# A change to a kernel

A Trainium2 kernel in Tile. Each change is traced through the code before it is run; then its result is given, and at the end why.

## The inputs

From the reference program:

~~~python
D_MODEL = 2048
BATCH = 1
SEQ = 256
DEPTH = 2
DEC_BATCH = 1
DEC_SEQ = 32
PAST_LEN = 256
CHUNK = 64
Q_BLOCK = 128
N_MIXERS = 2
N_RG = (DEPTH + 1) // 2
N_ATTN = DEPTH // 2
D_RNN = D_MODEL
RG_BLOCKS = 16
RG_BLK = D_RNN // RG_BLOCKS
RG_CONV_W = 4
RG_C = 8.0
N_HEADS = 8
HEAD_DIM = D_MODEL // (2 * N_HEADS)
D_ATT = 2 * N_HEADS * HEAD_DIM
D_FF = 5632
FFN_CONV_W = 3
EPS = 1e-6
NEG_INF = -1e30
kernel_name = "hybrid_rglru_diffattn_convffn_stream_step"
_drawn_inputs = setup_inputs
def setup_inputs(seed: int = 0) -> dict:
    key = jax.random.key(seed)
    ks = jax.random.split(key, 32)
    f32 = jnp.float32
    nrm = lambda k, shape, s: jax.random.normal(k, shape, f32) * s
    u_lam = jax.random.uniform(ks[13], (N_RG, D_RNN), f32, minval=0.9, maxval=0.999)
    return {
        "x_prompt": nrm(ks[0], (BATCH, SEQ, D_MODEL), 1.0),
        "x_sample": nrm(ks[1], (DEC_BATCH, DEC_SEQ, D_MODEL), 1.0),
        "state_rglru_conv": nrm(ks[2], (N_RG, DEC_BATCH, RG_CONV_W - 1, D_RNN), 1.0),
        "state_rglru_h": nrm(ks[3], (N_RG, DEC_BATCH, D_RNN), 0.5),
        "cache_attn_k": nrm(ks[4], (N_ATTN, DEC_BATCH, PAST_LEN, 2 * N_HEADS, HEAD_DIM), 1.0),
        "cache_attn_v": nrm(ks[5], (N_ATTN, DEC_BATCH, PAST_LEN, N_HEADS, 2 * HEAD_DIM), 1.0),
        "state_ffn_conv": nrm(ks[6], (DEPTH, DEC_BATCH, FFN_CONV_W - 1, 2 * D_FF), 1.0),
        "rg_norm": 1.0 + nrm(ks[7], (N_RG, D_MODEL), 0.02),
        "rg_w_in": nrm(ks[8], (N_RG, D_MODEL, 2 * D_RNN), D_MODEL ** -0.5),
        "rg_conv_w": nrm(ks[9], (N_RG, RG_CONV_W, D_RNN), RG_CONV_W ** -0.5),
        "rg_conv_b": nrm(ks[10], (N_RG, D_RNN), 0.01),
        "rg_gate_w": nrm(ks[11], (N_RG, RG_BLOCKS, RG_BLK, 2 * RG_BLK), RG_BLK ** -0.5),
        "rg_gate_b": nrm(ks[12], (N_RG, RG_BLOCKS, 2 * RG_BLK), 0.01),
        "rg_log_lambda": jnp.log(u_lam) - jnp.log1p(-u_lam),
        "rg_w_out": nrm(ks[14], (N_RG, D_RNN, D_MODEL), D_RNN ** -0.5),
        "at_norm": 1.0 + nrm(ks[15], (N_ATTN, D_MODEL), 0.02),
        "at_w_qkv": nrm(ks[16], (N_ATTN, D_MODEL, 3 * D_ATT), D_MODEL ** -0.5),
        "at_lambda": nrm(ks[17], (N_ATTN, 4, HEAD_DIM), 0.1),
        "at_subln": 1.0 + nrm(ks[18], (N_ATTN, 2 * HEAD_DIM), 0.02),
        "at_w_out": nrm(ks[19], (N_ATTN, D_ATT, D_MODEL), D_ATT ** -0.5),
        "ffn_norm": 1.0 + nrm(ks[20], (DEPTH, D_MODEL), 0.02),
        "ffn_w_up": nrm(ks[21], (DEPTH, D_MODEL, 2 * D_FF), D_MODEL ** -0.5),
        "ffn_conv_w": nrm(ks[22], (DEPTH, FFN_CONV_W, 2 * D_FF), FFN_CONV_W ** -0.5),
        "ffn_conv_b": nrm(ks[23], (DEPTH, 2 * D_FF), 0.01),
        "ffn_w_down": nrm(ks[24], (DEPTH, D_FF, D_MODEL), D_FF ** -0.5),
        "final_norm": 1.0 + nrm(ks[25], (D_MODEL,), 0.02),
    }
def setup_inputs(seed=0):
    import zlib
    import numpy as np
    out = dict(_drawn_inputs(seed))
    spreads = {}
    factors = {'rg_gate_b': 8.0,
     'at_norm': 2.732,
     'at_subln': 5.736,
     'ffn_conv_b': 4.666,
     'final_norm': 2.722}
    for name, (base, spread) in spreads.items():
        noise = np.random.default_rng([zlib.crc32(name.encode()), seed]).standard_normal(out[name].shape)
        drawn = base * np.exp(spread * noise) if base else spread * noise
        out[name] = __import__('jax').numpy.asarray(drawn.astype(out[name].dtype))
    for name, factor in factors.items():
        out[name] = (out[name] * factor).astype(out[name].dtype)
    return out
~~~

## The kernel

This version passes the check below.

~~~python
import math
from contextlib import ExitStack
import numpy as np
import concourse.bacc as bacc
import concourse.bass as bass
import concourse.tile as tile
from concourse import bass_utils, mybir
from concourse.masks import make_identity
F32 = mybir.dt.float32
F32R = mybir.dt.float32r
I32 = mybir.dt.int32
AF = mybir.ActivationFunctionType
OP = mybir.AluOpType
AX = mybir.AxisListType
P = 128
D = 2048
NS, NP = 32, 256
T = NS + NP
KC = D // P
DFF = 5632
NF = DFF // P
HALF = NF // 2
NH = 8
EPS = 1e-6
NEG = -1e30
LAM0 = 0.8 - 0.6 * math.exp(-0.3 * 1)
SCALE = 128.0 ** -0.5
REC_W = 296
REC_N = 292
REC_P = 36
UP_W = 292
UP_N = 290
UP_P = 34
RG_COLS = {}
FF_COLS = {}
def _cols(table, parts):
    off = 0
    for name, n in parts:
        table[name] = (off, n)
        off += n
    return off
N_RG = _cols(RG_COLS, [("norm", KC), ("cw", 4 * KC), ("cb", KC), ("gb", 2 * KC), ("ll", KC),
                       ("h0", KC), ("hist", 3 * KC), ("an", KC), ("sub", 2), ("fin", KC)])
N_FF = _cols(FF_COLS, [("n0", KC), ("n1", KC)]
             + [(f"{k}{l}", n * 2 * NF) for l in range(2) for k, n in (("w", 3), ("b", 1), ("h", 2))])
class Stream:
    def __init__(self):
        self.units = []
        self.pending = []
        self.done = set()
        self.seq = 0
    def at(self, due, fn):
        self.pending.append((due, self.seq, fn))
        self.seq += 1
    def chain(self, base, *stages):
        if stages:
            lag, fn = stages[0]
            def run():
                fn()
                self.chain(base, *stages[1:])
            self.at(base + lag, run)
    def run_due(self, now):
        while True:
            ready = [e for e in self.pending if e[0] <= now]
            if not ready:
                return
            e = min(ready, key=lambda a: (a[0], a[1]))
            self.pending.remove(e)
            e[2]()
    def force(self, keys):
        while any(k not in self.done for k in keys):
            e = min(self.pending, key=lambda a: (a[0], a[1]))
            self.pending.remove(e)
            e[2]()
def trunk(ctx, tc, d, prefetch=5, ahead=3):
    nc = tc.nc
    S = Stream()
    const = ctx.enter_context(tc.tile_pool(name="const", bufs=1))
    main = ctx.enter_context(tc.tile_pool(name="main", bufs=1))
    wpool = ctx.enter_context(tc.tile_pool(name="wpool", bufs=4))
    com = ctx.enter_context(tc.tile_pool(name="com", bufs=2))
    pacc = ctx.enter_context(tc.tile_pool(name="pacc", bufs=4, space=bass.MemoryType.PSUM))
    psS = ctx.enter_context(tc.tile_pool(name="psS", bufs=1, space=bass.MemoryType.PSUM))
    psA = ctx.enter_context(tc.tile_pool(name="psA", bufs=2, space=bass.MemoryType.PSUM))
    xx = [main.tile([P, 2 * T], F32, tag=f"x{c}", name=f"x{c}") for c in range(KC // 2)]
    x = [xx[c // 2][:, (c % 2) * T:(c % 2 + 1) * T] for c in range(KC)]
    xh = [main.tile([P, T], F32R, tag=f"xh{c}", name=f"xh{c}") for c in range(KC)]
    xl = [main.tile([P, T], F32R, tag=f"xl{c}", name=f"xl{c}") for c in range(KC)]
    Hh = [main.tile([P, T], F32R, tag=f"Hh{c}", name=f"Hh{c}") for c in range(KC)]
    Hl = [main.tile([P, T], F32R, tag=f"Hl{c}", name=f"Hl{c}") for c in range(KC)]
    crg = const.tile([P, N_RG], F32, tag="crg", name="crg")
    cff = const.tile([P, N_FF], F32, tag="cff", name="cff")
    ones = const.tile([P, P], F32, tag="ones", name="ones")
    ident = const.tile([P, P], F32, tag="ident", name="ident")
    lam = const.tile([P, 4], F32, tag="lam", name="lam")
    spc = const.tile([P, 5, KC], F32, tag="spc", name="spc")
    subc = const.tile([P, 2], F32, tag="subc", name="subc")
    st_conv = const.tile([P, KC, 2, 3], F32, tag="st_conv", name="st_conv")
    st_h = const.tile([P, KC, 2], F32, tag="st_h", name="st_h")
    st_ff = const.tile([P, 2 * NF, 2, 2], F32, tag="st_ff", name="st_ff")
    def rg(name, i, n=1):
        o = RG_COLS[name][0] + i
        return crg[:, o:o + n]
    def ff(name, i, n=1):
        o = FF_COLS[name][0] + i
        return cff[:, o:o + n]
    def r32(t):
        return t.bitcast(F32)
    def split(hi, lo, src):
        nc.scalar.activation(hi, src, AF.Copy)
        nc.vector.tensor_sub(lo, src, r32(hi))
    def norm_hi(c, gcol):
        nc.scalar.activation(xh[c], x[c], AF.Copy, scale=gcol)
    def norm_lo(c, gcol, key):
        nc.vector.scalar_tensor_tensor(xl[c], x[c], gcol, r32(xh[c]), op0=OP.mult, op1=OP.subtract)
        S.done.add((key, c))
    acc_box = {}
    def norm_sq(c, odd=False):
        sq = com.tile([P, T], F32, tag="sq", name="sq", bufs=4)
        nc.scalar.activation(sq, x[c], AF.Square)
        if c == 0:
            acc_box["a"] = com.tile([P, T], F32, tag="ssq", name="ssq", bufs=1)
            nc.gpsimd.tensor_copy(acc_box["a"], sq)
        elif odd:
            if c == 1:
                acc_box["b"] = rgp.tile([P, T], F32, tag="t", name="ssq1", bufs=4)
                nc.vector.tensor_copy(acc_box["b"], sq)
            else:
                nc.vector.tensor_add(acc_box["b"], acc_box["b"], sq)
        elif c == KC - 1:
            acc_box["b"] = sq
        else:
            nc.gpsimd.tensor_add(acc_box["a"], acc_box["a"], sq)
    def rsqrt_steps(total, n, tag):
        v = com.tile([P, T], F32, tag="nv", name="nv", bufs=1)
        z = com.tile([P, T], F32, tag="nz", name="nz", bufs=1)
        y = com.tile([P, T], F32, tag=tag, name=tag, bufs=1)
        def guess():
            nc.vector.tensor_scalar(v, total, 1.0 / n, EPS, op0=OP.mult, op1=OP.add)
            nc.vector.tensor_scalar(y.bitcast(I32), v.bitcast(I32), -0.5, float(0x5F3759DF),
                                    op0=OP.mult, op1=OP.add)
        def cubic():
            nc.vector.tensor_mul(z, y, y)
            nc.vector.tensor_mul(z, z, v)
            nc.vector.scalar_tensor_tensor(z, z, -10.0 / 3.0, z, op0=OP.add, op1=OP.mult)
            nc.vector.scalar_tensor_tensor(y, z, 5.0, y, op0=OP.add, op1=OP.mult)
        def newton():
            nc.vector.tensor_mul(z, y, y)
            nc.vector.scalar_tensor_tensor(z, z, -0.5 * (3.0 / 8.0) ** 3, v, op0=OP.mult, op1=OP.mult)
            nc.vector.scalar_tensor_tensor(y, z, 1.5 * 3.0 / 8.0, y, op0=OP.add, op1=OP.mult)
        return y, guess, cubic, newton
    rb_box = {}
    def norm_row(key):
        ps = psA.tile([P, 512], F32, tag="A", name="ssq_ps")
        nc.tensor.matmul(ps[:, :T], ones, acc_box["a"], start=True, stop=False)
        nc.tensor.matmul(ps[:, :T], ones, acc_box["b"], start=False, stop=True)
        rb_box["r"], *steps = rsqrt_steps(ps[:, :T], D, "rb")
        for f in steps:
            f()
        S.done.add((key, "r"))
    def evac_scaled(dst, ps, key):
        S.force([(key, "r")])
        nc.vector.tensor_mul(dst, ps, rb_box["r"][:, :ps.shape[-1]])
    def tile_units(src, m, k0, cuts, hi, lo, need, done, bank=None):
        st = {"ps": None, "bank": bank}
        out = []
        n = sum(cuts)
        a = 0
        for w in cuts:
            ks = list(range(a, a + w))
            out.append(dict(src=src[m, :, (k0 + a) * P:(k0 + a + w) * P], ks=ks, hi=hi, lo=lo, st=st,
                            first=a == 0, last=a + w == n, need=[need(k) for k in ks], done=done,
                            pre=None))
            a += w
        return out
    def phase(tiles, group):
        out = []
        head, rest = tiles[:group], tiles[group:]
        for i in range(max(len(t) for t in head)):
            for t in head:
                if i < len(t):
                    out.append(t[i])
        for t in rest:
            out += t
        S.units += out
        return out
    def residual_done(m, gcol, key, final, late=0):
        def done(i, ps):
            def s1():
                nc.vector.tensor_add(x[m], x[m], ps[:, :T])
                if final is None:
                    return
                if final:
                    norm_sq(m)
                    nc.scalar.activation(x[m], x[m], AF.Copy, scale=gcol)
                    S.done.add((key, m))
                    return
                if late == 0:
                    s2()
                else:
                    S.at(i + 1 + late, s2)
            def s2():
                norm_hi(m, gcol)
                norm_sq(m)
                S.at(i + 2 + late, lambda: norm_lo(m, gcol, key))
            S.at(i + 1, s1)
            if final is not None and m == KC - 1:
                S.at(i + 3, lambda: norm_row(key))
        return done
    rgp_cm = tc.tile_pool(name="rgp", bufs=2)
    rgp = rgp_cm.__enter__()
    pools = {"rg": (rgp_cm, rgp)}
    recbuf = [rgp.tile([P, REC_W], F32, tag=f"rec{i}", name=f"rec{i}", bufs=1) for i in range(2)]
    lamb = rgp.tile([P, 4, P], F32, tag="lamb", name="lamb", bufs=1)
    rgs = {}
    gws = {}
    def gate_weights_load(n):
        raw = rgp.tile([P, 256], F32, tag="gwr", name="gwr")
        nc.sync.dma_start(raw, d["w_gate"][n])
        gws[n] = raw
    def gate_weights_split(n):
        hi = rgp.tile([P, 256], F32R, tag="gwh", name="gwh")
        lo = rgp.tile([P, 256], F32R, tag="gwl", name="gwl")
        split(hi, lo, gws[n])
        gws[n] = (hi, lo)
    def rec_done(n):
        def done(i, ps):
            buf = recbuf[n % 2]
            e = rgs[n] = {}
            k = n % 2
            def s1():
                gate_weights_load(n)
                nc.gpsimd.tensor_copy(buf[:, 0:3], rg("hist", 3 * n, 3))
                S.force([("n0", "r")])
                rb = rb_box["r"]
                nc.vector.tensor_mul(buf[:, 3:35], ps[:, 0:NS], rb[:, 0:NS])
                nc.vector.tensor_mul(buf[:, 39:295], ps[:, NS:T], rb[:, NS:T])
                e["xc"] = rgp.tile([P, REC_N], F32, tag="xc", name="xc", bufs=4)
                nc.scalar.activation(e["xc"], buf[:, 0:REC_N], AF.Identity,
                                     scale=rg("cw", n), bias=rg("cb", n))
                nc.gpsimd.tensor_copy(st_conv[:, n, 0, :], buf[:, 292:295])
                nc.gpsimd.tensor_copy(st_conv[:, n, 1, :], buf[:, 32:35])
            def s2():
                for t in range(1, 4):
                    nc.vector.scalar_tensor_tensor(e["xc"], buf[:, t:t + REC_N], rg("cw", t * KC + n),
                                                   e["xc"], op0=OP.mult, op1=OP.add)
            def s3():
                e["h"] = rgp.tile([P, REC_N], F32R, tag="xch", name="xch")
                nc.scalar.activation(e["h"], e["xc"], AF.Copy)
                gate_weights_split(n)
            def s4():
                e["l"] = rgp.tile([P, REC_N], F32R, tag="xcl", name="xcl")
                nc.vector.tensor_sub(e["l"], e["xc"], r32(e["h"]))
            def s6():
                if k == 0:
                    gp = psS.tile([P, 2, 512], F32, tag="S", name="gate_ps")
                    e["gp"] = [gp[:, j, :REC_N] for j in range(2)]
                else:
                    e["gp"] = [psA.tile([P, 512], F32, tag="A", name="gate_ps")[:, :REC_N] for j in range(2)]
                wh, wl = gws[n]
                for j in range(2):
                    c0 = j * P
                    o = e["gp"][j]
                    nc.tensor.matmul(o, wh[:, c0:c0 + P], e["h"], start=True, stop=False)
                    nc.tensor.matmul(o, wh[:, c0:c0 + P], e["l"], start=False, stop=False)
                    nc.tensor.matmul(o, wl[:, c0:c0 + P], e["h"], start=False, stop=True)
            def s7():
                gp = e["gp"]
                r = rgp.tile([P, REC_N], F32, tag="r", name="r", bufs=2)
                e["i"] = rgp.tile([P, REC_N], F32, tag="ip", name="ip", bufs=4)
                nc.scalar.activation(r, gp[0], AF.Sigmoid, bias=rg("gb", 2 * n))
                nc.scalar.activation(e["i"], gp[1], AF.Sigmoid, bias=rg("gb", 2 * n + 1))
                e["t"] = rgp.tile([P, REC_N], F32, tag="t", name="t", bufs=4)
                nc.scalar.activation(e["t"], r, AF.Tanh, scale=spc[:, 0, n:n + 1])
                e["q"] = rgp.tile([P, REC_N], F32, tag="q", name="q", bufs=2)
                nc.scalar.activation(e["q"], e["t"], AF.Copy, bias=1.0)
                nc.gpsimd.tensor_mul(e["i"], e["i"], e["xc"])
            def s8():
                nc.vector.reciprocal(e["q"], e["q"])
                nc.gpsimd.tensor_mul(e["i"], e["i"], e["q"])
            def s9():
                e["a"] = rgp.tile([P, REC_N], F32, tag="a", name="a", bufs=4)
                nc.scalar.activation(e["a"], e["q"], AF.Copy, scale=2.0, bias=-1.0)
            w = (1, 2, 1, 1)[n] if n < 4 else 0
            stages = [(1, s1), (2, s2), (3, s3), (4, s4)]
            stages += [(t + w, f) for t, f in ((6, s6), (7, s7), (8, s8), (9, s9))]
            if k == 1:
                def s10():
                    for q in (n - 1, n):
                        u = rgs[q]
                        nc.scalar.activation(u["t"], u["t"], AF.Sqrt, scale=4.0)
                        nc.gpsimd.tensor_mul(u["i"], u["i"], u["t"])
                def s11(q):
                    def f():
                        u = rgs[q]
                        u["hs"] = rgp.tile([P, T], F32, tag="hs", name="hs", bufs=4)
                        nc.vector.tensor_tensor_scan(u["hs"][:, 0:NS], u["a"][:, 0:NS], u["i"][:, 0:NS],
                                                     rg("h0", q), op0=OP.mult, op1=OP.add)
                        nc.vector.tensor_tensor_scan(u["hs"][:, NS:T], u["a"][:, REC_P:REC_N],
                                                     u["i"][:, REC_P:REC_N], 0.0,
                                                     op0=OP.mult, op1=OP.add)
                        nc.gpsimd.tensor_copy(st_h[:, q, :], u["hs"][:, NS - 1:T:NP])
                        S.done.add(("hs", q))
                    return f
                stages += [(10 + w, s10), (11 + w, s11(n - 1)), (12 + w, s11(n))]
            S.chain(i + (1 if n < 2 else 0), *stages)
        return done
    def gate_done(n):
        def done(i, ps):
            e = {}
            k = n % 2
            def s1():
                e["y"] = rgp.tile([P, T], F32, tag="y", name="y", bufs=4)
                evac_scaled(e["y"], ps[:, :T], "n0")
            def s2():
                nc.scalar.activation(e["y"], e["y"], AF.Gelu_apprx_tanh)
            def s3():
                nc.gpsimd.tensor_mul(e["y"], e["y"], rgs[n]["hs"])
            def s4():
                nc.scalar.activation(Hh[n], e["y"], AF.Copy)
            def s5():
                nc.vector.tensor_sub(Hl[n], e["y"], r32(Hh[n]))
                S.done.add(("H0", n))
            w = 0 if k else 2
            S.at(i + 1, s1)
            S.at(i + 2 + w, s2)
            due = [i + 3 + w]
            def poll():
                if ("hs", n) in S.done:
                    s3()
                    S.chain(due[0], (1, s4), (2, s5))
                else:
                    due[0] += 1
                    S.at(due[0], poll)
            S.at(due[0], poll)
        return done
    ffx = {}
    def up_done(l, half, j, branch, pair):
        def done(i, ps):
            f = branch * NF + half * HALF + j
            key = f"n{2 * l + 1}"
            def s1():
                buf = pair.setdefault(("buf", branch), ffx["buf"][ffx["n"] % 3])
                ffx["n"] += 1
                nc.gpsimd.tensor_copy(buf[:, 0:2], ff(f"h{l}", 2 * f, 2))
                S.force([(key, "r")])
                rb = rb_box["r"]
                nc.vector.tensor_mul(buf[:, 2:34], ps[:, 0:NS], rb[:, 0:NS])
                nc.vector.tensor_mul(buf[:, 36:292], ps[:, NS:T], rb[:, NS:T])
                c = pair[branch] = ffx["pool"].tile([P, UP_N], F32, tag=f"c{branch}", name="c")
                nc.scalar.activation(c, buf[:, 0:UP_N], AF.Identity,
                                     scale=ff(f"w{l}", f), bias=ff(f"b{l}", f))
                nc.gpsimd.tensor_copy(st_ff[:, f, 0, :], buf[:, 290:292])
                nc.gpsimd.tensor_copy(st_ff[:, f, 1, :], buf[:, 32:34])
            def s2():
                c, buf = pair[branch], pair[("buf", branch)]
                for t in range(1, 3):
                    nc.vector.scalar_tensor_tensor(c, buf[:, t:t + UP_N], ff(f"w{l}", t * 2 * NF + f), c,
                                                   op0=OP.mult, op1=OP.add)
            def s3():
                nc.scalar.activation(pair[0], pair[0], AF.Gelu_apprx_tanh)
            def s3b():
                h = pair["h"] = ffx["pool"].tile([P, T], F32, tag="h", name="h")
                g, u = pair[0], pair[1]
                nc.vector.tensor_mul(h[:, 0:NS], g[:, 0:NS], u[:, 0:NS])
                nc.vector.tensor_mul(h[:, NS:T], g[:, UP_P:UP_N], u[:, UP_P:UP_N])
                nc.scalar.activation(ffx["h"][j], h, AF.Copy)
            def s4():
                nc.vector.tensor_sub(ffx["l"][j], pair["h"], r32(ffx["h"][j]))
                S.done.add((("up", l, half), j))
            if branch == 0:
                S.chain(i, (1, s1), (2, s2), (3, s3))
            else:
                S.chain(i, (1, s1), (2, s2), (3, s3b), (4, s4))
        return done
    at = {}
    def head_cache_load(h):
        p = at["pool"]
        kr = p.tile([P, 2, NP], F32, tag="kr", name="kr", bufs=1)
        vr = p.tile([P, 2, NP], F32, tag="vr", name="vr", bufs=1)
        nc.sync.dma_start(kr, d["cache_k"][h])
        nc.sync.dma_start(vr, d["cache_v"][h])
        at[("cr", h)] = (kr, vr)
    def head_cache_split(h, nm):
        p = at["pool"]
        if nm == "v":
            cv = at[("cv", h)] = p.tile([P, 2, 2, NP], F32R, tag="cv", name="cv", bufs=1)
            split(cv[:, :, 0, :], cv[:, :, 1, :], at[("cr", h)][1])
            return
        hi = p.tile([P, 2, T], F32R, tag="ckh", name="ch", bufs=1)
        lo = p.tile([P, 2, T], F32R, tag="ckl", name="cl", bufs=1)
        split(hi[:, :, 0:NP], lo[:, :, 0:NP], at[("cr", h)][0])
        at[("ck", h)] = (hi, lo)
    def qk_done(h, which, j):
        def done(i, ps):
            e = {}
            def s1():
                if which == "q" and j == 0:
                    head_cache_load(h)
                p = at["pool"]
                e["f"] = p.tile([P, T], F32, tag="qkf", name="qkf", bufs=3)
                evac_scaled(e["f"], ps[:, :T], "n2")
                e["h"] = p.tile([P, T], F32R, tag=f"{which}h{j}", name="qkh", bufs=1)
                nc.scalar.activation(e["h"], e["f"], AF.Copy)
            def s2():
                p = at["pool"]
                e["l"] = p.tile([P, T], F32R, tag=f"{which}l{j}", name="qkl", bufs=1)
                nc.vector.tensor_sub(e["l"], e["f"], r32(e["h"]))
                at[(which, h, j)] = (e["h"], e["l"])
                if which == "k":
                    ckh, ckl = at[("ck", h)]
                    nc.scalar.activation(ckh[:, j, NP:T], e["f"][:, 0:NS], AF.Copy)
                    nc.vector.tensor_sub(ckl[:, j, NP:T], e["f"][:, 0:NS], r32(ckh)[:, j, NP:T])
                if which == "q" and j == 1:
                    head_cache_split(h, "k")
            S.chain(i, (1, s1), (2, s2))
            if which == "k":
                S.at(i + 3, lambda: nc.sync.dma_start(d["o_k"][2 * h + j], e["f"]))
                if j == 1:
                    lags = (5, 6, 8, 11, 12) if h < NH - 1 else (4, 5, 6, 8, 9)
                    S.chain(i, *[(t, lambda f=f: f(h)) for t, f in
                                 zip(lags, (scores, softmax, combine, probs_t, probs_lo))])
                    S.at(i + 3, lambda: head_cache_split(h, "v"))
        return done
    def mm3(o, a, b, start=True, stop=True):
        (ah, al), (bh, bl) = a, b
        nc.tensor.matmul(o, ah, bh, start=start, stop=False)
        nc.tensor.matmul(o, ah, bl, start=False, stop=False)
        nc.tensor.matmul(o, al, bh, start=False, stop=stop)
    def cut(pair, *sl):
        return tuple(t[sl] for t in pair)
    def scores(h):
        al = slice(None)
        sp = psS.tile([P, 2, 512], F32, tag="S", name="sc_ps")
        at[("sp", h)] = sp
        at[("ss", h)] = []
        for j in range(2):
            q, k = at[("q", h, j)], at[("k", h, j)]
            mm3(sp[:, j, 0:128], cut(q, al, slice(32, 160)), cut(k, al, slice(32, 160)))
            mm3(sp[:, j, 128:384], cut(q, al, slice(160, 288)), cut(k, al, slice(32, 288)))
            ss = psA.tile([P, 512], F32, tag="A", name="ss_ps")
            ck = cut(at[("ck", h)], al, j)
            mm3(ss[:, 0:T], cut(q, al, slice(0, 128)), ck)
            at[("ss", h)].append(ss)
        nc.vector.memset(sp[0:64, :, 64:128], NEG)
        nc.vector.memset(sp[0:64, :, 320:384], NEG)
    def softmax(h):
        p = at["pool"]
        sp, ss = at[("sp", h)], at[("ss", h)]
        mx = p.tile([P, 6], F32, tag="mx", name="mx")
        sm = p.tile([P, 6], F32, tag="sm", name="sm")
        mxs = p.tile([P, 2], F32, tag="mxs", name="mxs")
        sms = p.tile([P, 2], F32, tag="sms", name="sms")
        nc.vector.tensor_reduce(mx[:, 0:2], sp[:, :, 0:128], axis=AX.X, op=OP.max)
        nc.vector.tensor_reduce(mx[:, 2:4], sp[:, :, 128:384], axis=AX.X, op=OP.max)
        nc.vector.tensor_scalar(mx[:, 0:4], mx[:, 0:4], -SCALE, None, op0=OP.mult)
        for j in range(2):
            nc.vector.tensor_reduce(mxs[0:NS, j:j + 1], ss[j][0:NS, 0:T], axis=AX.X, op=OP.max)
        nc.vector.tensor_scalar(mxs[0:NS], mxs[0:NS], -SCALE, None, op0=OP.mult)
        pp = p.tile([P, 2, 384], F32, tag="pp", name="pp", bufs=1)
        pps = at["pps"]
        for b, (lo, hi) in enumerate(((0, 128), (128, 384))):
            for j in range(2):
                c = 2 * b + j
                nc.scalar.activation(pp[:, j, lo:hi], sp[:, j, lo:hi], AF.Exp, scale=SCALE,
                                     bias=mx[:, c:c + 1], accum_out=sm[:, c:c + 1])
        for j in range(2):
            nc.scalar.activation(pps[0:NS, j, 0:T], ss[j][0:NS, 0:T], AF.Exp, scale=SCALE,
                                 bias=mxs[0:NS, j:j + 1], accum_out=sms[0:NS, j:j + 1])
        at[("p", h)] = (pp, pps, sm, sms)
    def combine(h):
        pp, pps, sm, sms = at[("p", h)]
        nc.vector.reciprocal(sm[:, 0:4], sm[:, 0:4])
        nc.vector.reciprocal(sms[0:NS], sms[0:NS])
        for c in (1, 3):
            nc.vector.tensor_scalar(sm[:, c:c + 1], sm[:, c:c + 1], lam[:, 3:4], None, op0=OP.mult)
        nc.vector.tensor_scalar(sms[0:NS, 1:2], sms[0:NS, 1:2], lam[0:NS, 3:4], None, op0=OP.mult)
        for b, (lo, hi) in enumerate(((0, 128), (128, 384))):
            nc.vector.tensor_scalar(pp[:, 0, lo:hi], pp[:, 0, lo:hi], sm[:, 2 * b:2 * b + 1], None,
                                    op0=OP.mult)
            nc.vector.scalar_tensor_tensor(pp[:, 0, lo:hi], pp[:, 1, lo:hi], sm[:, 2 * b + 1:2 * b + 2],
                                           pp[:, 0, lo:hi], op0=OP.mult, op1=OP.add)
        nc.vector.tensor_scalar(pps[0:NS, 0, 0:T], pps[0:NS, 0, 0:T], sms[0:NS, 0:1], None, op0=OP.mult)
        nc.vector.scalar_tensor_tensor(pps[0:NS, 0, 0:T], pps[0:NS, 1, 0:T], sms[0:NS, 1:2],
                                       pps[0:NS, 0, 0:T], op0=OP.mult, op1=OP.add)
    def probs_t(h):
        p = at["pool"]
        pp, pps = at[("p", h)][:2]
        tp = psA.tile([P, 512], F32, tag="A", name="pt_ps")
        ts = psA.tile([P, 512], F32, tag="A", name="pts_ps")
        for t, src in ((ts, pps), (tp, pp)):
            for b in range(3):
                nc.tensor.transpose(t[:, 128 * b:128 * b + 128], src[:, 0, 128 * b:128 * b + 128], ident)
        hi = p.tile([P, 384], F32R, tag="pth", name="pth", bufs=1)
        lo = p.tile([P, 384], F32R, tag="ptl", name="ptl", bufs=1)
        sm = at["pts"]
        three = ts[:, 0:384].rearrange("p (b t) -> p b t", b=3)[:, :, 0:NS]
        nc.scalar.activation(sm[:, 1:4, 1, :], three, AF.Copy)
        nc.scalar.activation(hi, tp[:, 0:384], AF.Copy)
        at[("pt", h)] = (hi, lo, sm, three, tp)
    def probs_lo(h):
        hi, lo, sm, three, tp = at[("pt", h)]
        nc.vector.tensor_sub(lo, tp[:, 0:384], r32(hi))
        nc.vector.tensor_sub(sm[:, 1:4, 0, :], three, r32(sm)[:, 1:4, 1, :])
        S.done.add(("pt", h))
    def v_done(h, e_):
        def done(i, ps):
            def s1():
                f = at["pool"].tile([P, T], F32, tag="vf", name="vf")
                evac_scaled(f, ps[:, :T], "n2")
                at[("vf", h, e_)] = f
            def s2():
                p = at["pool"]
                tp = psS.tile([P, 2, 512], F32, tag="S", name="vt_ps")
                for z in range(2):
                    f = at[("vf", h, z)]
                    nc.tensor.transpose(tp[:, 0, 128 * z:128 * z + 128], f[:, 32:160], ident)
                    nc.tensor.transpose(tp[:, 0, 256 + 128 * z:384 + 128 * z], f[:, 160:288], ident)
                    nc.tensor.transpose(tp[:, 1, 128 * z:128 * z + 128], f[:, 0:128], ident)
                vh, vl = (p.tile([P, 512], F32R, tag="vp" + z, name="vp", bufs=1) for z in "hl")
                vs = at["vs"]
                nc.scalar.activation(vh, tp[:, 0, :], AF.Copy)
                nc.scalar.activation(vs[0:NS, 0:256], tp[0:NS, 1, 0:256], AF.Copy)
                nc.vector.tensor_sub(vl, tp[:, 0, :], r32(vh))
                nc.vector.tensor_sub(vs[0:NS, 256:512], tp[0:NS, 1, 0:256], r32(vs)[0:NS, 0:256])
                at[("v", h)] = (vh, vl)
            S.at(i + 1, s1)
            S.at(i + 3, lambda: nc.sync.dma_start(d["o_v"][2 * h + e_], at[("vf", h, e_)]))
            if e_ == 1:
                lags = (4, 9, 11) if h < NH - 1 else (2, 6, 7)
                S.chain(i, (lags[0], s2), (lags[1], lambda: av(h)), (lags[2], lambda: subln(h, i + lags[2])))
        return done
    def av(h):
        S.force([("pt", h)])
        p = at["pool"]
        pt = at[("pt", h)][:2]
        sm = at[("pt", h)][2]
        cv = at[("cv", h)]
        al = slice(None)
        at[("o", h)] = []
        sqs = []
        if h < NH - 1:
            sp = psS.tile([P, 2, 512], F32, tag="S", name="os_ps")[:, 0, :]
        else:
            sp = psA.tile([P, 512], F32, tag="A", name="os_ps")
        for b in range(3):
            w = sm[:, b:b + 2].rearrange("p b z t -> p (b z t)")
            m = at["vs"] if b == 2 else cv[:, b].rearrange("p z e -> p (z e)")
            nc.tensor.matmul(sp, w, m, start=b == 0, stop=b == 2)
        half = at["osh"]
        nc.scalar.activation(half[64:P], sp[64:P, 256:512], AF.Copy)
        nc.vector.tensor_add(half[64:P], half[64:P], sp[64:P, 0:256])
        os_ps = []
        for e_ in range(2):
            o = psA.tile([P, 512], F32, tag="A", name="o_ps")
            v0 = cut(at[("v", h)], al, slice(128 * e_, 128 * e_ + 128))
            v1 = cut(at[("v", h)], al, slice(256 + 128 * e_, 384 + 128 * e_))
            mm3(o[:, 128:384], v0, cut(pt, al, slice(0, 256)), stop=False)
            mm3(o[:, 256:384], v1, cut(pt, al, slice(256, 384)), start=False)
            os_ps.append(o)
        for e_ in range(2):
            o = os_ps[e_]
            nc.tensor.transpose(o[:, 0:P], half[:, 128 * e_:128 * e_ + 128], ident)
            os_ = p.tile([P, T], F32, tag="os", name="os")
            nc.scalar.activation(os_, o[:, 96:384], AF.Copy)
            nc.vector.tensor_add(os_[:, 0:NS], os_[:, 0:NS], o[:, 64:96])
            at[("o", h)].append(os_)
        for e_ in range(2):
            sq = p.tile([P, T], F32, tag="osq", name="osq")
            nc.scalar.activation(sq, at[("o", h)][e_], AF.Square)
            sqs.append(sq)
        nc.gpsimd.tensor_add(sqs[0], sqs[0], sqs[1])
        at[("osq", h)] = sqs[0]
    def subln(h, now):
        ps = psA.tile([P, 512], F32, tag="A", name="osq_ps")
        nc.tensor.matmul(ps[:, :T], ones, at[("osq", h)], start=True, stop=True)
        r, *steps = rsqrt_steps(ps[:, :T], 256, "ro")
        def out():
            for e_ in range(2):
                nc.vector.scalar_tensor_tensor(at[("o", h)][e_], at[("o", h)][e_], subc[:, e_:e_ + 1], r,
                                               op0=OP.mult, op1=OP.mult)
                nc.scalar.activation(Hh[2 * h + e_], at[("o", h)][e_], AF.Copy)
        def out_lo():
            for e_ in range(2):
                c = 2 * h + e_
                nc.vector.tensor_sub(Hl[c], at[("o", h)][e_], r32(Hh[c]))
                S.done.add(("H1", c))
        steps += [out, out_lo]
        steps[0]()
        lags = (1, 2, 4, 5) if h < NH - 1 else (1, 2, 3, 4)
        S.chain(now, *zip(lags, steps[1:]))
    def need_of(key):
        return lambda k: (key, k)
    order = [("r", 0), ("r", 1), ("g", 0), ("g", 1), ("r", 2), ("r", 3)]
    for n in range(4, KC, 2):
        order += [("r", n), ("r", n + 1), ("g", n - 2), ("g", n - 1)]
    order += [("g", KC - 2), ("g", KC - 1)]
    tiles = [tile_units(d["w_in"], n + (KC if w == "r" else 0), 0, [8, 8] if n >= 2 else [2, 2, 4, 8],
                        xh, xl, need_of("n0"), rec_done(n) if w == "r" else gate_done(n))
             for w, n in order]
    phase(tiles, 4)
    def open_pool(name, old):
        def f():
            if old:
                cm = pools.pop(old)[0]
                cm.__exit__(None, None, None)
            cm = tc.tile_pool(name=name, bufs=2)
            pools[name] = (cm, cm.__enter__())
        return f
    phase([tile_units(d["w_rg_out"], m, 0, [8, 8], Hh, Hl, need_of("H0"),
                      residual_done(m, ff("n0", m), "n1", False)) for m in range(KC)], 4)
    def ffn(l, nkey_next, gnext, final, old):
        name = f"ffn{l}"
        def begin():
            open_pool(name, old)()
            p = pools[name][1]
            ffx["pool"] = p
            ffx["n"] = 0
            ffx["h"] = Hh + [p.tile([P, T], F32R, tag=f"Hh{c}", name="Hhx", bufs=1) for c in range(KC, HALF)]
            ffx["l"] = Hl + [p.tile([P, T], F32R, tag=f"Hl{c}", name="Hlx", bufs=1) for c in range(KC, HALF)]
            ffx["buf"] = [p.tile([P, UP_W], F32, tag=f"up{c}", name=f"up{c}", bufs=1) for c in range(3)]
            for b in ffx["buf"]:
                nc.gpsimd.memset(b[:, 34:36], 0.0)
        for half in range(2):
            tiles = []
            for j in range(HALF):
                pair = {}
                for br in range(2):
                    m = br * NF + half * HALF + j
                    tiles.append(tile_units(d[f"w_up{l}"], m, 0, [8, 8], xh, xl, need_of(f"n{2 * l + 1}"),
                                            up_done(l, half, j, br, pair)))
            us = phase(tiles, 4 if half == 0 else 1)
            if half == 0:
                us[0]["pre"] = begin
            hi, lo = LazyList(ffx, "h"), LazyList(ffx, "l")
            phase([tile_units(d[f"w_dn{l}"], m, half * HALF, [8, 7, 7], hi, lo, need_of(("up", l, half)),
                              residual_done(m, gnext(m), nkey_next, None if half == 0 else final))
                   for m in range(KC)], 4)
    class LazyList:
        def __init__(self, box, key):
            self.box, self.key = box, key
        def __getitem__(self, i):
            return self.box[self.key][i]
    ffn(0, "n2", lambda m: rg("an", m), False, "rg")
    def attn_begin():
        nc.scalar.dma_start(d["o_ffn0"], st_ff.rearrange("p f s r -> p (f s r)"))
        open_pool("attn", "ffn0")()
        at["pool"] = pools["attn"][1]
        for name, shape, dt, part in (("pts", [P, 4, 2, NS], F32R, lambda t: r32(t)[:, 0]),
                                      ("vs", [P, 512], F32R, r32),
                                      ("pps", [P, 2, 384], F32, lambda t: t),
                                      ("osh", [P, 256], F32, lambda t: t)):
            at[name] = at["pool"].tile(shape, dt, tag=name, name=name, bufs=1)
            nc.gpsimd.memset(part(at[name]), 0.0)
    tiles = []
    for h in range(NH):
        for w, base in (("q", 0), ("k", KC)):
            for j in range(2):
                tiles.append(tile_units(d["w_qkv"], base + 2 * h + j, 0, [8, 8], xh, xl, need_of("n2"),
                                        qk_done(h, w, j)))
        for e_ in range(2):
            tiles.append(tile_units(d["w_qkv"], 2 * KC + 2 * h + e_, 0, [8, 8], xh, xl, need_of("n2"),
                                    v_done(h, e_)))
    ua = phase(tiles, 4)
    ua[0]["pre"] = attn_begin
    phase([tile_units(d["w_at_out"], m, 0, [8, 4, 4] if m < 6 else [4, 4, 8] if m < 8 else [8, 8],
                      Hh, Hl, need_of("H1"),
                      residual_done(m, ff("n1", m), "n3", False, 5 + m if m < 6 else 0),
                      m - 4 if m in (4, 5) else None)
           for m in range(KC)], 6)
    ffn(1, "n4", lambda m: rg("fin", m), True, "attn")
    S.at(len(S.units) - 3 * KC + 8,
         lambda: nc.sync.dma_start(d["o_ffn1"], st_ff.rearrange("p f s r -> p (f s r)")))
    units = S.units
    def load(u, raw=None):
        n = len(u["ks"]) * P
        u["raw"] = raw or wpool.tile([P, 1024], F32, tag="wr", name="wr", bufs=4)
        nc.sync.dma_start(u["raw"][:, :n], u["src"])
    def cut_hi(u):
        n = len(u["ks"]) * P
        u["wh"] = wpool.tile([P, 1024], F32R, tag="wh", name="wh")
        nc.scalar.activation(u["wh"][:, :n], u["raw"][:, :n], AF.Copy)
    def cut_lo(u):
        n = len(u["ks"]) * P
        u["wl"] = wpool.tile([P, 1024], F32R, tag="wl", name="wl")
        nc.vector.tensor_sub(u["wl"][:, :n], u["raw"][:, :n], r32(u["wh"])[:, :n])
    def cutw(u):
        cut_hi(u)
        cut_lo(u)
    nc.vector.memset(ones, 1.0)
    for b in recbuf:
        nc.gpsimd.memset(b, 0.0)
    def load_x(a, b):
        for c in range(a, b):
            nc.sync.dma_start(x[c], d["x"][c // 2][:, (c % 2) * T:(c % 2 + 1) * T])
    def split_x(a, b):
        for c in range(a, b):
            norm_hi(c, rg("norm", c))
            norm_lo(c, rg("norm", c), "n0")
    def square_x(a, b):
        for c in range(a, b):
            norm_sq(c, odd=c % 2 == 1)
    def coef():
        l = rg("ll", 0, KC)
        o, e, s, s2, q = (spc[:, i, :] for i in range(5))
        nc.scalar.activation(e, l, AF.Abs)
        nc.scalar.activation(e, e, AF.Exp, scale=-1.0)
        nc.gpsimd.tensor_scalar(s, e, 2.0, None, op0=OP.add)
        nc.vector.reciprocal(s, s)
        nc.gpsimd.tensor_mul(s, s, e)
        nc.gpsimd.tensor_mul(s2, s, s)
        nc.gpsimd.memset(q, 1.0 / 17)
        for k in range(7, -1, -1):
            nc.gpsimd.tensor_mul(q, q, s2)
            nc.gpsimd.tensor_scalar(q, q, 1.0 / (2 * k + 1), None, op0=OP.add)
        nc.gpsimd.tensor_mul(q, q, s)
        nc.gpsimd.tensor_scalar(q, q, 8.0, None, op0=OP.mult)
        nc.gpsimd.tensor_scalar(o, l, -4.0, 0.0, op0=OP.mult, op1=OP.max)
        nc.gpsimd.tensor_add(o, o, q)
    nc.sync.dma_start(crg, d["p_rg"])
    for i in range(12):
        tag = "hs" if i < 4 else "y"
        load(units[i], rgp.tile([P, T], F32, tag=tag, name="w0", bufs=4) if i < 8 else None)
        if i in (0, 4, 8):
            load_x(i // 2, max(i, 2))
    load_x(8, KC)
    make_identity(nc, ident)
    cutw(units[0])
    split_x(0, 2)
    for u in units[1:4]:
        cutw(u)
    coef()
    def side_loads():
        nc.sync.dma_start(cff, d["p_ff"])
        nc.sync.dma_start(lamb, d["p_lam"].partition_broadcast(P))
    def lam_setup():
        pr = lamb[:, 0:4:2, :]
        nc.vector.tensor_mul(pr, lamb[:, 0:4:2, :], lamb[:, 1:4:2, :])
        nc.vector.tensor_reduce(lam[:, 0:2], pr, axis=AX.X, op=OP.add)
        nc.scalar.activation(lam[:, 0:2], lam[:, 0:2], AF.Exp)
        nc.vector.tensor_sub(lam[:, 2:3], lam[:, 1:2], lam[:, 0:1])
        nc.vector.tensor_scalar(lam[:, 3:4], lam[:, 2:3], -LAM0, None, op0=OP.add)
        nc.vector.tensor_scalar(subc, rg("sub", 0, 2), 1.0 - LAM0, None, op0=OP.mult)
    for t, c, n in ((1, 2, 2), (3, 4, 2), (5, 6, 2), (7, 8, 4), (8, 12, 4)):
        S.at(t, lambda c=c, n=n: split_x(c, c + n))
    for t, c, n in ((9, 0, 4), (10, 4, 4), (11, 8, 4), (12, 12, 4)):
        S.at(t, lambda c=c, n=n: square_x(c, c + n))
    S.at(14, lambda: norm_row("n0"))
    S.at(24, side_loads)
    S.at(40, lam_setup)
    def rg_states():
        nc.scalar.dma_start(d["o_conv"], st_conv.rearrange("p c s r -> p (c s r)"))
        nc.scalar.dma_start(d["o_h"], st_h.rearrange("p c s -> p (c s)"))
    S.at(72 + 14, rg_states)
    spare = {}
    dma_ptr, cut_ptr = 12, 4
    for i, u in enumerate(units):
        while dma_ptr < len(units) and dma_ptr <= i + prefetch:
            load(units[dma_ptr])
            dma_ptr += 1
        cuts = units[cut_ptr:i + ahead + 1]
        cut_ptr += len(cuts)
        for c in cuts:
            cut_hi(c)
        S.run_due(i)
        for c in cuts:
            cut_lo(c)
        if u["pre"]:
            u["pre"]()
        S.force(u["need"])
        if u["first"]:
            bank = u["st"]["bank"]
            if bank is None:
                u["st"]["ps"] = pacc.tile([P, 512], F32, tag="acc", name="acc")
            else:
                if bank == 0:
                    spare["ps"] = psS.tile([P, 2, 512], F32, tag="S", name="spare")
                u["st"]["ps"] = spare["ps"][:, bank, :]
        ps = u["st"]["ps"]
        nk = len(u["ks"])
        for z, k in enumerate(u["ks"]):
            o = ps[:, :T]
            wh, wl = u["wh"][:, z * P:(z + 1) * P], u["wl"][:, z * P:(z + 1) * P]
            h, lo = u["hi"][k], u["lo"][k]
            nc.tensor.matmul(o, wh, h, start=u["first"] and z == 0, stop=False)
            nc.tensor.matmul(o, wh, lo, start=False, stop=False)
            nc.tensor.matmul(o, wl, h, start=False, stop=u["last"] and z == nk - 1)
        if u["last"]:
            u["done"](i, ps)
    S.run_due(10 ** 9)
    rb = rb_box["r"]
    for c in range(KC):
        eng = nc.gpsimd if c in (1, 4, 7, 10, 13) else nc.vector
        eng.tensor_mul(x[c], x[c], rb)
        if c < 2:
            nc.sync.dma_start(d["y"][0][:, c * T:(c + 1) * T], x[c])
        elif c % 2:
            nc.sync.dma_start(d["y"][c // 2], xx[c // 2])
    for cm, _ in list(pools.values())[::-1]:
        cm.__exit__(None, None, None)
def build(arrays, outs):
    nc = bacc.Bacc("TRN2", target_bir_lowering=False, num_devices=1)
    d = {}
    for k, a in arrays.items():
        d[k] = nc.dram_tensor(k, a.shape, mybir.dt.from_np(a.dtype), kind="ExternalInput").ap()
    for k, s in outs.items():
        d[k] = nc.dram_tensor(k, s, F32, kind="ExternalOutput").ap()
    with tile.TileContext(nc) as tc, ExitStack() as ctx:
        with tc.manual_schedule():
            trunk(ctx, tc, d)
    nc.finalize()
    return nc
def vec(a):
    a = a.reshape(-1, a.shape[-1] // P, P)
    return a.transpose(2, 0, 1).reshape(P, -1)
def rows(a):
    a = a.reshape(a.shape[0], -1, P)
    return a.transpose(2, 1, 0).reshape(P, -1)
def weight(a):
    k, m = a.shape
    return np.ascontiguousarray(
        a.reshape(k // P, P, m // P, P).transpose(2, 1, 0, 3)).reshape(m // P, P, k)
def kernel(x_prompt, x_sample, state_rglru_conv, state_rglru_h, cache_attn_k, cache_attn_v,
           state_ffn_conv, rg_norm, rg_w_in, rg_conv_w, rg_conv_b, rg_gate_w, rg_gate_b,
           rg_log_lambda, rg_w_out, at_norm, at_w_qkv, at_lambda, at_subln, at_w_out,
           ffn_norm, ffn_w_up, ffn_conv_w, ffn_conv_b, ffn_w_down, final_norm):
    g = {k: np.asarray(v) for k, v in locals().items()}
    a = {}
    xt = np.concatenate([g["x_sample"][0], g["x_prompt"][0]], axis=0)
    a["x"] = np.ascontiguousarray(xt.T.reshape(KC // 2, 2, P, T).transpose(0, 2, 1, 3)).reshape(KC // 2, P, 2 * T)
    a["p_rg"] = np.ascontiguousarray(np.concatenate([
        vec(g["rg_norm"]), vec(g["rg_conv_w"][0]), vec(g["rg_conv_b"]),
        rows(g["rg_gate_b"][0].reshape(KC, 2, P).transpose(1, 0, 2).reshape(2, D)),
        vec(g["rg_log_lambda"]), vec(g["state_rglru_h"][0]), rows(g["state_rglru_conv"][0, 0]),
        vec(g["at_norm"]), vec(g["at_subln"]), vec(g["final_norm"][None])], axis=1))
    parts = [vec(g["ffn_norm"][0:1]), vec(g["ffn_norm"][1:2])]
    for l in range(2):
        parts += [vec(g["ffn_conv_w"][l]), vec(g["ffn_conv_b"][l:l + 1]), rows(g["state_ffn_conv"][l, 0])]
    a["p_ff"] = np.ascontiguousarray(np.concatenate(parts, axis=1))
    a["p_lam"] = np.ascontiguousarray(g["at_lambda"][0])
    a["w_gate"] = np.ascontiguousarray(g["rg_gate_w"][0])
    a["w_in"] = weight(g["rg_w_in"][0])
    a["w_rg_out"] = weight(g["rg_w_out"][0])
    a["w_qkv"] = weight(g["at_w_qkv"][0])
    a["w_at_out"] = weight(g["at_w_out"][0])
    for l in range(2):
        a[f"w_up{l}"] = weight(g["ffn_w_up"][l])
        a[f"w_dn{l}"] = weight(g["ffn_w_down"][l])
    a["cache_k"] = np.ascontiguousarray(
        g["cache_attn_k"][0, 0].reshape(NP, NH, 2, P).transpose(1, 3, 2, 0))
    a["cache_v"] = np.ascontiguousarray(
        g["cache_attn_v"][0, 0].reshape(2, P, NH, 256).transpose(2, 1, 0, 3))
    outs = {"y": (KC // 2, P, 2 * T), "o_conv": (P, KC * 6), "o_h": (P, KC * 2), "o_k": (2 * NH, P, T),
            "o_v": (2 * NH, P, T), "o_ffn0": (P, 8 * NF), "o_ffn1": (P, 8 * NF)}
    nc = build(a, outs)
    res = bass_utils.run_bass_kernel_spmd(nc, [a], core_ids=[0]).results[0]
    r = {k: np.asarray(res[k]) for k in outs}
    y = r["y"].reshape(KC // 2, P, 2, T).transpose(0, 2, 1, 3).reshape(D, T).T
    conv = r["o_conv"].reshape(P, KC, 2, 3).transpose(2, 3, 1, 0).reshape(2, 1, 1, 3, D)
    hst = r["o_h"].reshape(P, KC, 2).transpose(2, 1, 0).reshape(2, 1, 1, D)
    k = r["o_k"].reshape(D, T).T
    v = r["o_v"].reshape(D, T).T
    fc = np.stack([r[f"o_ffn{l}"].reshape(P, 2 * NF, 2, 2).transpose(2, 3, 1, 0).reshape(2, 2, 2 * DFF)
                   for l in range(2)])
    c = np.ascontiguousarray
    return (c(y[NS:][None]), c(y[:NS][None]),
            c(conv[0]), c(hst[1]), c(k[NS:].reshape(1, 1, NP, 2 * NH, P)),
            c(v[NS:].reshape(1, 1, NP, NH, 256)), c(fc[:, 0][:, None]),
            c(conv[1]), c(hst[0]), c(k[:NS].reshape(1, 1, NS, 2 * NH, P)),
            c(v[:NS].reshape(1, 1, NS, NH, 256)), c(fc[:, 1][:, None]))
~~~

## The check

Each version is built for the chip and then run in the instruction-level simulator with its race detector on. The run must end, and the outputs must be finite and agree with the reference within bounds. A version can fail by a data race, a semaphore race, a deadlock, NaN or inf, wrong values, a read of memory that it has not written, or a refusal by the build. The simulator fills memory that was never written with NaN and refuses most reads of bytes that still belong to an earlier tile. Tile gives a tile its slot at its first write; tiles of one tag take their slots in the order in which the code first writes them, while other ready work may be reordered; a deadlock over slots is found when the kernel is built.

## Change 1, to the kernel above

~~~diff
--- before.py
+++ after.py
@@ -23,6 +23,7 @@
 NH = 8
 EPS = 1e-6
 NEG = -1e30
+FIRST = 6
 LAM0 = 0.8 - 0.6 * math.exp(-0.3 * 1)
 SCALE = 128.0 ** -0.5
 REC_W = 296
@@ -215,7 +216,7 @@
     rgs = {}
     gws = {}
     def gate_weights_load(n):
-        raw = rgp.tile([P, 256], F32, tag="gwr", name="gwr")
+        raw = rgp.tile([P, 256], F32, tag="gwr", name="gwr", bufs=3)
         nc.sync.dma_start(raw, d["w_gate"][n])
         gws[n] = raw
     def gate_weights_split(n):
@@ -235,7 +236,7 @@
                 rb = rb_box["r"]
                 nc.vector.tensor_mul(buf[:, 3:35], ps[:, 0:NS], rb[:, 0:NS])
                 nc.vector.tensor_mul(buf[:, 39:295], ps[:, NS:T], rb[:, NS:T])
-                e["xc"] = rgp.tile([P, REC_N], F32, tag="xc", name="xc", bufs=4)
+                e["xc"] = rgp.tile([P, REC_N], F32, tag="xc", name="xc", bufs=5)
                 nc.scalar.activation(e["xc"], buf[:, 0:REC_N], AF.Identity,
                                      scale=rg("cw", n), bias=rg("cb", n))
                 nc.gpsimd.tensor_copy(st_conv[:, n, 0, :], buf[:, 292:295])
@@ -281,8 +282,9 @@
             def s9():
                 e["a"] = rgp.tile([P, REC_N], F32, tag="a", name="a", bufs=4)
                 nc.scalar.activation(e["a"], e["q"], AF.Copy, scale=2.0, bias=-1.0)
-            w = (1, 2, 1, 1)[n] if n < 4 else 0
-            stages = [(1, s1), (2, s2), (3, s3), (4, s4)]
+            w = (1, 2, 3, 3, 4, 2)[n] if n < 6 else 0
+            v = w if n > 1 else 0
+            stages = [(1, s1), (2, s2), (3 + v, s3), (4 + v, s4)]
             stages += [(t + w, f) for t, f in ((6, s6), (7, s7), (8, s8), (9, s9))]
             if k == 1:
                 def s10():
@@ -303,14 +305,14 @@
                         S.done.add(("hs", q))
                     return f
                 stages += [(10 + w, s10), (11 + w, s11(n - 1)), (12 + w, s11(n))]
-            S.chain(i + (1 if n < 2 else 0), *stages)
+            S.chain((21, 22, 23, 25, 25, 29)[n] if n < 6 else i, *stages)
         return done
     def gate_done(n):
         def done(i, ps):
             e = {}
             k = n % 2
             def s1():
-                e["y"] = rgp.tile([P, T], F32, tag="y", name="y", bufs=4)
+                e["y"] = rgp.tile([P, T], F32, tag="y", name="y", bufs=5)
                 evac_scaled(e["y"], ps[:, :T], "n0")
             def s2():
                 nc.scalar.activation(e["y"], e["y"], AF.Gelu_apprx_tanh)
@@ -595,10 +597,11 @@
     for n in range(4, KC, 2):
         order += [("r", n), ("r", n + 1), ("g", n - 2), ("g", n - 1)]
     order += [("g", KC - 2), ("g", KC - 1)]
-    tiles = [tile_units(d["w_in"], n + (KC if w == "r" else 0), 0, [8, 8] if n >= 2 else [2, 2, 4, 8],
-                        xh, xl, need_of("n0"), rec_done(n) if w == "r" else gate_done(n))
-             for w, n in order]
-    phase(tiles, 4)
+    tiles = [tile_units(d["w_in"], n + (KC if w == "r" else 0), 0, [8, 8] if t >= FIRST else [2, 2, 4, 8],
+                        xh, xl, need_of("n0"), rec_done(n) if w == "r" else gate_done(n),
+                        t - 4 if t in (4, 5) else None)
+             for t, (w, n) in enumerate(order)]
+    phase(tiles, FIRST)
     def open_pool(name, old):
         def f():
             if old:
@@ -690,9 +693,9 @@
     nc.vector.memset(ones, 1.0)
     for b in recbuf:
         nc.gpsimd.memset(b, 0.0)
-    def load_x(a, b):
-        for c in range(a, b):
-            nc.sync.dma_start(x[c], d["x"][c // 2][:, (c % 2) * T:(c % 2 + 1) * T])
+    def load_x(*pairs):
+        for c in pairs:
+            nc.sync.dma_start(xx[c], d["x"][c])
     def split_x(a, b):
         for c in range(a, b):
             norm_hi(c, rg("norm", c))
@@ -717,19 +720,27 @@
         nc.gpsimd.tensor_scalar(q, q, 8.0, None, op0=OP.mult)
         nc.gpsimd.tensor_scalar(o, l, -4.0, 0.0, op0=OP.mult, op1=OP.max)
         nc.gpsimd.tensor_add(o, o, q)
-    nc.sync.dma_start(crg, d["p_rg"])
-    for i in range(12):
-        tag = "hs" if i < 4 else "y"
-        load(units[i], rgp.tile([P, T], F32, tag=tag, name="w0", bufs=4) if i < 8 else None)
-        if i in (0, 4, 8):
-            load_x(i // 2, max(i, 2))
-    load_x(8, KC)
+    nc.sync.dma_start(crg[:, 0:KC], d["p_rg"][:, 0:KC])
+    for i in range(16):
+        raw = None
+        if i < 2 * FIRST:
+            tag, n = (("hs", T), ("y", T), ("a", REC_N))[i // 4]
+            raw = rgp.tile([P, n], F32, tag=tag, name="w0", bufs=5 if tag == "y" else 4)
+        load(units[i], raw)
+        if i == 0:
+            load_x(0)
+        elif i == FIRST - 1:
+            load_x(1)
+            nc.sync.dma_start(crg[:, KC:], d["p_rg"][:, KC:])
+        elif i == 2 * FIRST - 1:
+            load_x(2, 3)
+    load_x(4, 5, 6, 7)
     make_identity(nc, ident)
     cutw(units[0])
     split_x(0, 2)
     for u in units[1:4]:
         cutw(u)
-    coef()
+    S.at(8, coef)
     def side_loads():
         nc.sync.dma_start(cff, d["p_ff"])
         nc.sync.dma_start(lamb, d["p_lam"].partition_broadcast(P))
@@ -741,19 +752,19 @@
         nc.vector.tensor_sub(lam[:, 2:3], lam[:, 1:2], lam[:, 0:1])
         nc.vector.tensor_scalar(lam[:, 3:4], lam[:, 2:3], -LAM0, None, op0=OP.add)
         nc.vector.tensor_scalar(subc, rg("sub", 0, 2), 1.0 - LAM0, None, op0=OP.mult)
-    for t, c, n in ((1, 2, 2), (3, 4, 2), (5, 6, 2), (7, 8, 4), (8, 12, 4)):
+    for t, c, n in ((3, 2, 2), (9, 4, 2), (10, 6, 2), (14, 8, 4), (16, 12, 4)):
         S.at(t, lambda c=c, n=n: split_x(c, c + n))
-    for t, c, n in ((9, 0, 4), (10, 4, 4), (11, 8, 4), (12, 12, 4)):
+    for t, c, n in ((17, 0, 4), (18, 4, 4), (19, 8, 4), (20, 12, 4)):
         S.at(t, lambda c=c, n=n: square_x(c, c + n))
-    S.at(14, lambda: norm_row("n0"))
-    S.at(24, side_loads)
-    S.at(40, lam_setup)
+    S.at(21, lambda: norm_row("n0"))
+    S.at(28, side_loads)
+    S.at(44, lam_setup)
     def rg_states():
         nc.scalar.dma_start(d["o_conv"], st_conv.rearrange("p c s r -> p (c s r)"))
         nc.scalar.dma_start(d["o_h"], st_h.rearrange("p c s -> p (c s)"))
-    S.at(72 + 14, rg_states)
+    S.at(2 * 2 * KC + 2 * FIRST + 14, rg_states)
     spare = {}
-    dma_ptr, cut_ptr = 12, 4
+    dma_ptr, cut_ptr = 16, 4
     for i, u in enumerate(units):
         while dma_ptr < len(units) and dma_ptr <= i + prefetch:
             load(units[dma_ptr])
~~~

### Trace

1. The hunks, in order.
 - `FIRST = 6` is a new constant.
 - Tag "gwr" goes from 2 to 3 slots, and "xc" from 4 to 5.
 - `w` and `v` re-time the recurrent chains for n < 6, whose base becomes (21,22,23,25,25,29) in place of `i + 1` for n < 2 and `i` for the others.
 - Tag "y" goes to 5 slots.
 - The w_in tiles 0..5 get cuts [2,2,4,8]; tiles 4 and 5 get banks 0 and 1 of an "S" tile; `phase(tiles, 6)`.
 - `load_x` loads whole pairs into `xx[c]`.
 - `crg` loads in two parts; 16 preloads use "hs", "y", "a" slots and four "wr" slots.
 - `coef` is deferred to 8; split, square, norm_row, side loads and rg_states are re-timed.

2. Units. The first six order entries are r0, r1, g0, g1, r2, r3. `phase(tiles, 6)` interleaves four units each, so units 0-5 are ks 0-1, 6-11 ks 2-3, 12-17 ks 4-7, 18-23 ks 8-15. The last units are r0=18, r1=19, g0=20, g1=21, r2=22, r3=23. Then r4 is 24-25, r5 26-27, g2 28-29, g3 30-31. Total w_in: 24+26*2=76 = 2*2*16+12, so `rg_states` falls at 90, matching the old 72+14.

3. Needs. Units 6-11 need k 2-3, and `S.at(3, split_x(2,4))` precedes. Units 12-17 need 4-7: due at 9 and 10. Units 18+ need 8-15: due 14 and 16. `S.force` finds all done. Units 0-5 need 0-1, done by `split_x(0, 2)`. `norm_hi` reads `crg[:, 0:16]`, which `RG_COLS` places first ("norm", KC), filled by the first DMA. `load_x(0)` fills x0 and x1; pairs 1..7 fill the rest. `d["x"][c]` is [P, 2T], the shape of `xx[c]`.

4. Does `coef` read ll before its load? At i = FIRST-1 the preload loop issues `crg[:, KC:]`, before the main loop, so at 8 it is ordered by data dependency. `spc` is first read by `s7` of n=0 at 21+8=29.

5. Raw tiles. "hs" takes units 0-3 as [P,288], "y" 4-7, "a" 8-11 as [P,292]; each holds 2*128=256 columns, which fits. Units 12-15 have 4*128=512 in "wr" 1024. `dma_ptr=16`: at i=11, unit 16 is loaded, needing "wr" slot of unit 12. Unit 12's cuts are emitted at i=9 (cut through i+3). At i=11 cuts reach unit 14; the emission is behind the readers of unit 12. At i=12 unit 17 reuses 13's slot, cut at i=10. Good.

6. Slot "y" has 5 slots, four used by raws. "a" has 4, all raws, cut by i=8. Weight tiles "wh"/"wl" have 4 slots: at step i units up to i+3 are cut; the slot of unit i-1 is reused by i+3, whose matmuls are emitted. Unchanged.

7. PSUM. Tiles 0-3 take four "acc" slots at units 0-3; tile 4 with bank 0 creates "spare" in "S" (2 banks), tile 5 uses `spare["ps"][:, 1, :]`. Total banks are 4+2+2=8. Both groups are on separate banks, so `start` clears only its own. Later, r4 (tile 6) at unit 24, r5 at 26, g2 at 28 and g3 at 30 each need an "acc" slot, one of those that r0, r1, g0 and g1 leave.

8. Is r0's PSUM read emitted before unit 24's first write? Chain base 21: s1 at 22, `S.at` fires at i=22 since unit 18's done has run. r1 base 22: s1 at 23. g0 done i=20: s1 at 21. g1 s1 at 22. r2 base 23: s1 at 24, base 25 for n=3: s1 at 26. All readers precede reuse.

9. `norm_row` at 21 and g0's s1 at 21: `norm_row` was queued earlier with a lower seq, so it goes first. `acc_box["b"]` takes "t" through `norm_sq(c==1, odd)`; square runs at 17-20.

10. Who next takes "S"? `s6` of n=0 at 21+6+1=28 takes psS bufs=1. The spare tile's last read is r3's s1 at 26. n=2: w=3, s6 at 23+9=32, after n=0's s7 at 21+8=29. n=4: w=4, s6 at 25+10=35, s7 36; n=2's s7 is 33. But r4's done runs at i=25 with base 25: s1 at 26+... stage lag 1 gives 26. n=6: its order index is 10, units 32-33, base 33, s6 39. No overlap.

11. Odd n uses two psA "A" slots: n=1 w=2: s6 22+8=30, s7 31. n=3 w=3: s6 34, s7 35. n=5 done at 27, base 29, w=2: s6 37, s7 38. n=7: units 34-35, base 35, s6 41. `norm_row`'s "A" is read at 21. Fine.

12. `recbuf[n % 2]`: n=0 s1 at 22, s2 at 23; n=2 s1 24, s2 25; n=4 s1 26, s2 27; n=6 s1 34. Odd: n=1 s1 23, s2 24; n=3 26, 27; n=5 30, 31; n=7 36. Each s2 precedes the next overwrite.

13. "gwr" with 3 slots: s1 times are n0 22, n1 23, n2 24, n3 26, n4 26, n5 30. Splits (s3): n0 24, n1 25, n2 23+6=29, n3 25+6=31, n4 25+7=32, n5 29+5=34. Loads in order: n0, n1, n2 take three slots; n3 and n4 at 26 take n0's (split 24) and n1's (25); n5 at 30 takes n2's (29); n6 at 34 takes n3's (31). Closed.

14. "gwh"/"xch" with 2 slots, freed at s6: s3 24 (n0), 25 (n1), 29 (n2, n0's s6 28), 31 (n3, n1's 30), 32 (n4, n2's 32). At 32 both n2's s6 and n4's s3 are due: which is emitted first? `run_due` orders by due then seq. n2's s6 is pushed when its s4 ran, at 23+7=30; n4's s3 is pushed when its s2 ran, at 27. The lower seq is n4's s3, so it goes first.

15. So at 32 n4's s3 writes a third "xch" tile while n2 and n3 hold the two slots (n2's h is last read by s6, emitted next). Could the emission differ? n4: `S.chain(25, ...)`, s2 lag 2 runs at 27 and queues s3 at 25+3+4=32. n2: s4 at 23+4+3=30 queues s6 at 23+6+3=32. Both are due 32 and `min` uses seq; s3's seq is the earlier.16. Does that wait close into a cycle? n4's s3 on ScalarE waits for n2's three-matmul groups in `s6`. Those need n2's h, l and split gate weights (29, 30), the "S" slot freed by n0's s7 (29), and TensorE work up to unit 31, whose cuts came at 28. None sits behind n4's s3, so TensorE proceeds and the slot frees. The same tie recurs at 34: n5's s3 (29+5, queued at 31) precedes n3's s6 (25+9, queued at 32); that s6 needs the two "A" slots freed by n1's s7 at 31. It is a stall without a cycle, provided ready TensorE work can pass, as the check states.

17. Other tags.
 - "xc" (5): n5 at 30 takes n0's, freed by s7 at 29; n6 at 34 takes n1's, freed at 31.
 - "t" and "ip" (4): n4's s7 at 36 follows n1's s10 (34) and n0's scan (35).
 - "q" (2): n2 at 33 follows n0's s9 (31); n4 at 36 follows n2's s9 (35).
 - "a" (4): n4's s9 at 38 follows n0's scan.
 - "y" (5): g0..g3 at 21, 22, 30, 32, g4 at 38; g0 leaves after its scan at 35, about 37.

18. Space, padded to 32 bytes: main 92160, const 8672, wpool 49152, com 10368, sum 160352. `rgp`: rec 2368, lamb 2048, gate weights 7168, xc 5920, xch+xcl 4736, r 2368, ip 4736, t 4736, q 2368, a 4736, y 5760, hs 4608, sum 51552. The total is 211904 against about 212,800, so it fits by about 900 bytes; the Trainium skill's SBUF page gives about 208 KiB as usable.

19. Operands: VectorE reads r2 and r3 from the spare with one PSUM input each (`ps` against SBUF `rb`), which is legal. `side_loads` at 28 and `lam_setup` at 44 precede their readers in the later phases; `lamb` is used nowhere between.

20. Forecast: no fault is certain. The riskiest new accesses are the spare "S" tile, closed by r3's s1 at 26 before `s6` at 28, and the two s3/s6 ties, where the needed matmuls depend on nothing behind the wait. A slot deadlock is the remaining risk; a pass is more likely.

Verdict before the run: it passes the check (chance of passing: 73 in 100).

### Result

The version passed the check. It also gave the right result on a Trainium2 chip.

## Why change 1 passed

A near version deadlocked:

~~~text
DeadlockException: Deadlock detected!
Tile xc_909 (needed by I-910, InstActivation from kernel.py::240) is waiting for a slot of tag 'xc' (without tag= or offset=, a tile's tag is its name) of pool 'rgp' (bufs=4); all of that tag's slots are held by xc_717, xc_758, xc_802, xc_892.
Tile gate_ps_1097 (needed by I-1098, InstMatmult from kernel.py::265) is waiting for a slot of tag 'S' of pool 'psS' (bufs=1); all of that tag's slots are held by gate_ps_984.
Tile gwr_1003 (needed by I-1004, InstDMACopy from kernel.py::220) is waiting for a slot of tag 'gwr' (without tag= or offset=, a tile's tag is its name) of pool 'rgp' (bufs=2); all of that tag's slots are held by gwr_887, gwr_904.
[cut]
~~~

From that version to this one (the hunks that bear on the fault; 2 others are left out):

~~~diff
--- before.py
+++ after.py
@@ -217,5 +217,5 @@
     gws = {}
     def gate_weights_load(n):
-        raw = rgp.tile([P, 256], F32, tag="gwr", name="gwr")
+        raw = rgp.tile([P, 256], F32, tag="gwr", name="gwr", bufs=3)
         nc.sync.dma_start(raw, d["w_gate"][n])
         gws[n] = raw
@@ -237,5 +237,5 @@
                 nc.vector.tensor_mul(buf[:, 3:35], ps[:, 0:NS], rb[:, 0:NS])
                 nc.vector.tensor_mul(buf[:, 39:295], ps[:, NS:T], rb[:, NS:T])
-                e["xc"] = rgp.tile([P, REC_N], F32, tag="xc", name="xc", bufs=4)
+                e["xc"] = rgp.tile([P, REC_N], F32, tag="xc", name="xc", bufs=5)
                 nc.scalar.activation(e["xc"], buf[:, 0:REC_N], AF.Identity,
                                      scale=rg("cw", n), bias=rg("cb", n))
@@ -283,6 +283,7 @@
                 e["a"] = rgp.tile([P, REC_N], F32, tag="a", name="a", bufs=4)
                 nc.scalar.activation(e["a"], e["q"], AF.Copy, scale=2.0, bias=-1.0)
-            w = (1, 2, 1, 1)[n] if n < 4 else 0
-            stages = [(1, s1), (2, s2), (3, s3), (4, s4)]
+            w = (1, 2, 3, 3, 4, 2)[n] if n < 6 else 0
+            v = w if n > 1 else 0
+            stages = [(1, s1), (2, s2), (3 + v, s3), (4 + v, s4)]
             stages += [(t + w, f) for t, f in ((6, s6), (7, s7), (8, s8), (9, s9))]
             if k == 1:
@@ -305,5 +306,5 @@
                     return f
                 stages += [(10 + w, s10), (11 + w, s11(n - 1)), (12 + w, s11(n))]
-            S.chain((21, 22, 23, 25)[n] if n < 4 else i, *stages)
+            S.chain((21, 22, 23, 25, 25, 29)[n] if n < 6 else i, *stages)
         return done
     def gate_done(n):
~~~

The tightest place is tag `xc`. The Trainium skill gives ScalarE a strict FIFO queue. Every `xc` is first written by `s1`'s activation and last read in `s7`, by a GpSimd multiply that needs ScalarE's sigmoid.

In the near version n=0..3 hold all four slots. At 26 n=4's `s1` asks for a fifth, but n=0's `s7` comes at 29, later on ScalarE. That is the message's first wait: `xc_909` behind `xc_717` and three others. The `gate_ps_1097` and `gwr_1003` waits likely follow: n=2's `s6` needs n=0's `s7`, and n=5's load needs a split, both behind the stalled ScalarE.

Here `bufs=5` serves n=4. Base 29 puts n=5's `s1` at 30, after n=0's `s7` at 29; base 27 would give 28, short again even with five slots. The lag `v` moves n=4's `s3` from 28 to 32, behind n=0's `s7`, whose release of "S" lets n=2's `s6` free an `xch` slot. The third `gwr` slot lets n=4's load at 26 take n=1's, split at 25; with two it would wait for n=2's split at 29, which follows `cut_hi` of unit 32, loaded later on the same sync queue (not run). The deciding rule, slots freed only by work not queued behind the waiter, comes from the code, the skill and the message.

The trace in hindsight. Step 17 decided it, with steps 13 to 16: `xc` of n=5 at 30 against n=0's `s7` at 29, five slots for n=0..4, three `gwr` slots, and the ties at 32 and 34. The recounts hold: 76 units, 211904 bytes, about 900 to spare. The pass settles the doubt of steps 16 and 20: the `xch` ties stall without a cycle. Step 16's proviso that TensorE work "can pass" was a guess it did not need, since no TensorE instruction in front of the wanted `s6` depends on the waiting ScalarE write.

To carry over. When more chains of a software pipeline start early, set each tag's slot count against the number of chains that write it before the first one's last reader, and check that neither this reader nor anything it needs is behind the waiting write on the same in-order engine or behind a load on the same queue.
